# A change to a kernel

A Trainium2 kernel in Tile for eight cores. Each change is traced through the code before it is run; then its result is given, and at the end why.

## The inputs

From the reference program:

~~~python
D_MODEL = 1024
BATCH = 1
SEQ = 1024
DEPTH = 1
CHUNK = 64
Q_BLOCK = 128
N_DIFF_HEADS = 4
DIFF_HEAD_DIM = 64
ATTN_WIDTH = N_DIFF_HEADS * 2 * DIFF_HEAD_DIM
SSM_WIDTH = D_MODEL - ATTN_WIDTH
SSM_GROUP_CH = 16
SSM_GROUPS = SSM_WIDTH // SSM_GROUP_CH
SSM_STATE = 64
MIX_WIDTH = ATTN_WIDTH + SSM_WIDTH
IN_PROJ_WIDTH = 3 * ATTN_WIDTH + SSM_WIDTH
N_EXPERT_GROUPS = 4
EXPERTS_PER_GROUP = 8
N_EXPERTS = N_EXPERT_GROUPS * EXPERTS_PER_GROUP
INNER_TOP_K = 2
D_EXPERT = D_MODEL // 2
MOE_BLOCK = 128
LN_EPS = 1e-5
RMS_EPS = 1e-5
kernel_name = "hymba_style_diffattn_s5_hiermoe_deepnorm"
~~~

The reference program's inputs, by name, type and shape, before any split over the cores:

~~~text
x: bfloat16 [1, 1024, 1024]
w_in: bfloat16 [1, 1024, 2048]
lam_q1: bfloat16 [1, 64]
lam_k1: bfloat16 [1, 64]
lam_q2: bfloat16 [1, 64]
lam_k2: bfloat16 [1, 64]
subln_g: bfloat16 [1, 128]
ssm_a_re: bfloat16 [1, 32, 64]
ssm_a_im: bfloat16 [1, 32, 64]
ssm_log_dt: bfloat16 [1, 32]
ssm_b_re: bfloat16 [1, 32, 64, 16]
ssm_b_im: bfloat16 [1, 32, 64, 16]
ssm_c_re: bfloat16 [1, 32, 16, 64]
ssm_c_im: bfloat16 [1, 32, 16, 64]
ssm_d: bfloat16 [1, 32, 16]
w_glu: bfloat16 [1, 512, 512]
b_glu: bfloat16 [1, 512]
w_out: bfloat16 [1, 1024, 1024]
ln1_g: bfloat16 [1, 1024]
ln1_b: bfloat16 [1, 1024]
w_router_group: bfloat16 [1, 1024, 4]
w_router_expert: bfloat16 [1, 1024, 32]
w_exp_gate: bfloat16 [1, 32, 1024, 512]
w_exp_up: bfloat16 [1, 32, 1024, 512]
w_exp_down: bfloat16 [1, 32, 512, 1024]
ln2_g: bfloat16 [1, 1024]
ln2_b: bfloat16 [1, 1024]
~~~

## The kernel

This version passes the check below. Parts that the changes do not touch are left out, as marked.

~~~python
import math
from contextlib import ExitStack
import concourse.bass as bass
from concourse import masks, mybir
from concourse.kernels.custom_comms.operand import get_peer_info
from concourse.libnrt import PhysicalAddress, logical_to_physical_core_id
BF = mybir.dt.bfloat16
F32 = mybir.dt.float32
U32 = mybir.dt.uint32
AF = mybir.ActivationFunctionType
ALU = mybir.AluOpType
AX = mybir.AxisListType
RG = [list(range(8))]
C8 = ("core_a", "core_b", "hbm")
ALPHA = 2.0 ** 0.25
ALPHA_HI = 1.1875
ALPHA_LO = ALPHA - ALPHA_HI
LAM_INIT = 0.8 - 0.6 * math.exp(0.0)
MAGIC = 12582912.0
TWO_PI = 2.0 * math.pi
I32 = mybir.dt.int32
def input_shard_spec():
    g = (None, C8)
    return {
        "ssm_a_re": g + (None,),
        "ssm_a_im": g + (None,),
        "ssm_log_dt": g,
        "ssm_b_re": g + (None, None),
        "ssm_b_im": g + (None, None),
        "ssm_c_re": g + (None, None),
        "ssm_c_im": g + (None, None),
        "ssm_d": g + (None,),
    }
def kernel(tc, ins, outs):
# ... lines 35 to 37 left out
    with ExitStack() as top:
        E = top.enter_context
        E(nc.allow_non_contiguous_dma(reason="small parameter loads"))
        E(nc.allow_low_precision(reason="bf16 operands"))
        const = E(tc.sbuf_pool(name="const", bufs=1))
# ... lines 43 to 46 left out
        def pA():
            return psA.tile([128, 1024], F32, name="pa", tag="pa")
        def pB(shape=(128, 512), dt=F32):
            return psB.tile(list(shape), dt, name="pb", tag="pb")
        V = nc.vector
        G = nc.gpsimd
        S = nc.scalar
        _n = [0]
        pool_ = [None]
        def st(shape, dt=F32):
            _n[0] += 1
            return pool_[0].tile(list(shape), dt, name=f"sp{_n[0]}")
        def tt(o, a, b, op, eng=V):
            eng.tensor_tensor(out=o, in0=a, in1=b, op=op)
        def ts(o, a, s1, op0, s2=None, op1=None, eng=V):
            if op1 is None:
                eng.tensor_scalar(out=o, in0=a, scalar1=s1, scalar2=None, op0=op0)
            else:
                eng.tensor_scalar(out=o, in0=a, scalar1=s1, scalar2=s2, op0=op0, op1=op1)
        wout = const.tile([128, 8, 1024], BF, name="wout")
        wglu = const.tile([128, 4, 512], BF, name="wglu")
        bglu = const.tile([128, 4], BF, name="bglu")
        wrt = const.tile([128, 8, 36], BF, name="wrt")
        subg = const.tile([128, 1], BF, name="subg")
        x_own = const.tile([128, 1024], BF, name="x_own")
        lamv = const.tile([128, 4, 64], BF, name="lamv")
        lnb = const.tile([128, 2, 1024], BF, name="lnb")
        lnb2 = const.tile([128, 2, 256], BF, name="lnb2")
        Gw = wexp.tile([128, 4, 8, 512], BF, name="Gw")
        Uw = wexp.tile([128, 4, 8, 512], BF, name="Uw")
        Dw = wexp.tile([128, 4, 4, 1024], BF, name="Dw")
        hd = nc.dram_tensor("hd", [1024, 1024], BF)
        yd = nc.dram_tensor("yd", [1024, 1024], BF)
# ... lines 80 to 83 left out
        x_sb = [xp.tile([128, 1024], BF, name=f"x{t}") for t in range(8)]
        xv = ins["x"][0].rearrange("(t p) d -> t p d", p=128)
        wqk = ep.tile([128, 8, 128], BF, name="wqk")
        wv = ep.tile([128, 8, 128], BF, name="wv")
        wu = ep.tile([128, 8, 64], BF, name="wu")
        win = ins["w_in"][0].rearrange("(k p) n -> p k n", p=128)
        are = ep.tile([128, 2], BF, name="are")
        aim = ep.tile([128, 2], BF, name="aim")
        ldt = ep.tile([128, 2], BF, name="ldt")
        bre = ep.tile([128, 2, 16], BF, name="bre")
        bim = ep.tile([128, 2, 16], BF, name="bim")
        craw = ep.tile([64, 2, 64], BF, name="craw")
        dcol = ep.tile([128, 1], BF, name="dcol")
        nc.sync.dma_start(out=x_sb[0][:], in_=xv[0])
        for g2 in range(2):
            nc.sync.dma_start(out=ldt[64 * g2:64 * g2 + 64, :],
                              in_=ins["ssm_log_dt"][:, g2::2].to_broadcast([64, 2]))
        nc.sync.dma_start(out=are[:], in_=ins["ssm_a_re"][0].rearrange("(q g) p -> (g p) q", g=2))
        nc.sync.dma_start(out=aim[:], in_=ins["ssm_a_im"][0].rearrange("(q g) p -> (g p) q", g=2))
        nc.sync.dma_start(out=bre[:], in_=ins["ssm_b_re"][0].rearrange("(q g) p c -> (g p) q c", g=2))
        nc.sync.dma_start(out=bim[:], in_=ins["ssm_b_im"][0].rearrange("(q g) p c -> (g p) q c", g=2))
        nc.sync.dma_start(out=craw[:, 0], in_=ins["ssm_c_re"][0].rearrange("g c p -> (g c) p"))
        nc.sync.dma_start(out=craw[:, 1], in_=ins["ssm_c_im"][0].rearrange("g c p -> (g c) p"))
        for g2 in range(2):
            nc.sync.dma_start(out=dcol[64 * g2:64 * g2 + 64], in_=ins["ssm_d"][0].rearrange("g (c o) -> (g c) o", o=1))
        ident = const.tile([128, 128], BF, name="ident")
        masks.make_identity(nc, ident[:])
        for t in range(1, 8):
            G.dma_start(out=x_sb[t][:], in_=xv[t])
        nc.scalar.dma_start(out=wu[:], in_=win[:, :, bass.ds(pid * 64 + 1536, 64)])
        nc.scalar.dma_start(out=wqk[:, :, 0:64], in_=win[:, :, bass.ds(pid * 64, 64)])
        nc.scalar.dma_start(out=wqk[:, :, 64:128], in_=win[:, :, bass.ds(pid * 64 + 512, 64)])
        nc.sync.dma_start(out=wv[:], in_=win[:, :, bass.ds((pid >> 1) * 128 + 1024, 128)])
        nc.sync.dma_start(out=wglu[:], in_=ins["w_glu"][0].rearrange("(q a) n -> q a n", a=4))
        nc.sync.dma_start(out=bglu[:], in_=ins["b_glu"][0].rearrange("(q a) -> q a", a=4))
        for i, n in enumerate(("lam_q1", "lam_k1", "lam_q2", "lam_k2")):
            nc.sync.dma_start(out=lamv[:, i], in_=ins[n][0:1, :].to_broadcast([128, 64]))
        nc.sync.dma_start(out=subg[:], in_=ins["subln_g"][0:1, :].rearrange("o p -> p o"))
        nc.sync.dma_start(out=wrt[:, :, 0:4], in_=ins["w_router_group"][0].rearrange("(k p) n -> p k n", p=128))
        nc.sync.dma_start(out=wrt[:, :, 4:36], in_=ins["w_router_expert"][0].rearrange("(k p) n -> p k n", p=128))
        nc.sync.dma_start(out=x_own[:], in_=ins["x"][0, bass.ds(pid * 128, 128), :])
        nc.sync.dma_start(out=wout[:, 0:4], in_=ins["w_out"][0, 0:512].rearrange("(h d) n -> d h n", d=128))
        nc.sync.dma_start(out=wout[:, 4:8], in_=ins["w_out"][0, 512:1024].rearrange("(q a) n -> q a n", a=4))
        zero = const.tile([128, 256], BF, name="zero")
        nc.vector.memset(zero[:], 0.0)
        hist = []
        def bounded(i_):
            if len(hist) >= 3:
                tc.add_manual_dep(
                    i_.ins, hist[-3].ins.name,
                    mybir.DependencyInfo(mybir.DependencyClass.Sync, mybir.DependencyReason.DATA),
                    reason="bounded weight prefetch")
            hist.append(i_)
        def load(e, which):
            for dst, nm, kk in ((Gw, "w_exp_gate", 8), (Uw, "w_exp_up", 8), (Dw, "w_exp_down", 4)):
                if nm[6] in which:
                    src = ins[nm][0, bass.ds(pid + 8 * e, 1)].rearrange("o (k p) f -> p (o k) f", p=128)
                    for hf in range(2):
                        ks = slice(hf * kk // 2, (hf + 1) * kk // 2)
                        bounded(nc.sync.dma_start(out=dst[:, e, ks], in_=src[:, ks]))
        def hold(eng, e, which, src):
            for dst, nm, kk in ((Gw, "g", 8), (Uw, "u", 8), (Dw, "d", 4)):
                if nm in which:
                    for hf in range(2):
                        eng(dst[0:1, e, hf * kk // 2, 0:1], src)
        load(0, "gud")
        for i, n in enumerate(("ln1_g", "ln1_b")):
            bounded(nc.sync.dma_start(out=lnb[:, i], in_=ins[n][0:1, :].to_broadcast([128, 1024])))
        for i, n in enumerate(("ln2_g", "ln2_b")):
            nc.sync.dma_start(out=lnb2[:, i], in_=ins[n][0:1, :].rearrange("o (c f) -> o c f", c=4).to_broadcast([32, 4, 256]))
        load(1, "gud")
        mrow = const.tile([1, 128], BF, name="mrow")
        G.memset(mrow[:, 0:64], 1.0)
        G.memset(mrow[:, 64:128], 0.0)
        mneg = const.tile([1, 128], BF, name="mneg")
        G.memset(mneg[:, 0:64], 0.0)
        G.memset(mneg[:, 64:128], -30000.0)
        iota = const.tile([128, 128], F32, name="iota")
        G.iota(iota[:], pattern=[[1, 128]], base=0, channel_multiplier=0, allow_small_or_imprecise_dtypes=True)
        ares = const.tile([128, 2, 128], BF, name="ares")
        rsel = const.tile([128, 4, 2, 132], BF, name="rsel")
        G.memset(rsel[:], 0.0)
        for i, c_ in enumerate((ALPHA_HI, ALPHA_LO)):
            S.mul(ares[:, i], ident[:], 4.0 * c_)
            S.mul(rsel[:, :, i, 3:131:4], ident[:].rearrange("p (q m) -> p q m", q=4), c_)
        iota8 = const.tile([128, 128, 8], BF, name="iota8")
        G.iota(iota8[:], pattern=[[1, 128], [0, 8]], base=0, channel_multiplier=0, allow_small_or_imprecise_dtypes=True)
        eps = const.tile([128, 1], F32, name="eps")
        G.memset(eps[:], 1e-5)
        pairm = const.tile([128, 128], F32, name="pairm")
        G.memset(pairm[:], 0.25)
        G.affine_select(out=pairm[:], in_=pairm[:], pattern=[[-4, 32], [0, 4]], compare_op=ALU.is_ge, fill=0.0, base=0, channel_multiplier=1)
        G.affine_select(out=pairm[:], in_=pairm[:], pattern=[[4, 32], [0, 4]], compare_op=ALU.is_ge, fill=0.0, base=3, channel_multiplier=-1)
        nhalf = const.tile([128, 4], F32, name="nhalf")
        G.memset(nhalf[:], -0.5)
        triu = const.tile([128, 128], BF, name="triu")
        masks.make_upper_triangular(nc, triu[:], 1.0, diag=False)
        ones = const.tile([128, 128], BF, name="ones")
        G.memset(ones[:], 1.0)
        info = const.tile([128, 8, 4, 4], BF, name="info")
        G.iota(info[:, :, :, 0], pattern=[[128, 8], [0, 4]], base=0, channel_multiplier=0,
               allow_small_or_imprecise_dtypes=True)
        G.iota(info[:, :, :, 1], pattern=[[0, 8], [0, 4]], base=0, channel_multiplier=1,
               allow_small_or_imprecise_dtypes=True)
        G.memset(info[:, :, :, 2], 1.0)
        thr = const.tile([128, 4, 7], F32, name="thr")
        G.iota(thr[:], pattern=[[0, 4], [128, 7]], base=128, channel_multiplier=0, allow_small_or_imprecise_dtypes=True)
        xT = ep.tile([128, 8, 1024], BF, name="xT")
        qT = ep.tile([128, 1024], BF, name="qT")
        kT = ep.tile([128, 1024], BF, name="kT")
# ... lines 194 to 196 left out
        vA = ep.tile([128, 8, 129], BF, name="vA")
        G.memset(vA[:, :, 128:129], 1.0)
        u2 = ep.tile([128, 4, 128], BF, name="u2")
        nma = ep.tile([128, 8], BF, name="nma")
# ... lines 201 to 203 left out
        G.affine_select(out=m4[:], in_=m4[:], pattern=[[-16, 4]], compare_op=ALU.is_ge, fill=0.0, base=0, channel_multiplier=1)
        G.affine_select(out=m4[:], in_=m4[:], pattern=[[16, 4]], compare_op=ALU.is_ge, fill=0.0, base=15, channel_multiplier=-1)
# ... lines 206 to 209 left out
        def xtr(t):
            tp = pB((128, 8, 128), BF)
            for k in range(8):
                nc.tensor.transpose(tp[:, k], x_sb[t][:, k * 128:(k + 1) * 128], ident[:])
            tcs = slice(t * 128, (t + 1) * 128)
            V.tensor_copy(xT[:, 0:4, tcs], tp[:, 0:4])
            S.copy(xT[:, 4:8, tcs], tp[:, 4:8])
        def proj_u(n):
            cs = slice(n * 512, (n + 1) * 512)
            u_ps = pB((64, 512))
            for k in range(8):
                nc.tensor.matmul(u_ps[:], lhsT=wu[:, k], rhs=xT[:, k, cs], start=(k == 0), stop=(k == 7))
            upv = u_ps[:].rearrange("p (c a q) -> p q a c", a=4, q=2)
            S.copy(u2[0:64, :, n * 64:(n + 1) * 64], upv[:, 1])
            V.tensor_copy(u2[64:128, :, n * 64:(n + 1) * 64], upv[:, 0])
        def proj_qk(n):
            cs = slice(n * 512, (n + 1) * 512)
            q_ps = pB()
            for k in range(8):
                nc.tensor.matmul(q_ps[:], lhsT=wqk[:, k], rhs=xT[:, k, cs], start=(k == 0), stop=(k == 7))
            S.copy(qT[0:64, cs], q_ps[0:64])
            S.copy(kT[0:64, cs], q_ps[64:128])
        def proj_v(t4):
            v_ps = pB((128, 4, 128))
            for tt_ in range(4):
                t = t4 * 4 + tt_
                for k in range(8):
                    nc.tensor.matmul(v_ps[:, tt_], lhsT=xT[:, k, t * 128:(t + 1) * 128], rhs=wv[:, k],
                                     start=(k == 0), stop=(k == 7))
            S.copy(vA[:, t4 * 4:t4 * 4 + 4, 0:128], v_ps[:])
        def row_max(qb):
            nk = (qb + 1) * 128
            qs = slice(qb * 128, qb * 128 + 128)
            s1 = pA()
            for c0 in range(0, nk, 512):
                c1 = min(nk, c0 + 512)
                last = c1 == nk
                nc.tensor.matmul(s1[:, c0:c1], lhsT=qT[:, qs], rhs=kT[:, c0:c1], start=True, stop=not last)
                if last:
                    nc.tensor.matmul(s1[:, nk - 128:nk], lhsT=mrow[:], rhs=mneg[:], start=False, stop=True)
            V.tensor_reduce(out=nma[:, qb:qb + 1], in_=s1[:, 0:nk], axis=AX.X, op=ALU.max, negate=True)
        def max_row(t4):
            rw = pB((1, 512))
            for q4 in range(4):
                nc.tensor.matmul(rw[:, q4 * 128:q4 * 128 + 128], lhsT=nma[:, 4 * t4 + q4:4 * t4 + q4 + 1], rhs=ident[:],
                                 start=True, stop=True)
            S.copy(qT[64:65, t4 * 512:t4 * 512 + 512], rw[:])
        def scores(qb):
            nk = (qb + 1) * 128
            qs = slice(qb * 128, qb * 128 + 128)
            s2_ = pA()
            for kb in range(qb + 1):
                nc.tensor.matmul(s2_[:, kb * 128:kb * 128 + 128], lhsT=kT[:, kb * 128:kb * 128 + 128], rhs=qT[:, qs],
                                 start=True, stop=kb < qb)
            nc.tensor.matmul(s2_[:, qb * 128:nk], lhsT=mneg[:], rhs=mrow[:], start=False, stop=True)
            PT = ep2.tile([128, 1024], BF, name="PT")
            S.activation(PT[:, 0:nk], s2_[:, 0:nk], AF.Exp, scale=0.125)
            return PT
        def values(qb, PT):
            ops = pB((128, 129))
            for kb in range(qb + 1):
                nc.tensor.matmul(ops[:], lhsT=PT[:, kb * 128:kb * 128 + 128], rhs=vA[:, kb], start=(kb == 0), stop=(kb == qb))
            rs = ep2.tile([128, 1], F32, name="rs")
            V.reciprocal(rs[:], ops[:, 128:129])
            S.mul(o_all[:, qb], ops[:, 0:128], rs[:, 0:1])
        ET = mybir.EngineType
        msched = ExitStack()
        msched.enter_context(tc.manual_schedule(engines={ET.PE, ET.DVE, ET.Activation}))
        for t in range(4):
            xtr(t)
# ... lines 280 to 299 left out
        ang = ep.tile([128, 2, 2, 128], F32, name="ang")
        for gp in range(2):
            ts(ang[:, 0, gp], iota[:], tf[:, 6 + gp:7 + gp], ALU.mult)
            ts(ang[:, 1, gp], iota[:], tf[:, 6 + gp:7 + gp], ALU.mult, 0.25, ALU.add)
        angr = st([128, 2, 2, 128])
        ts(angr[:], ang[:], MAGIC, ALU.add, MAGIC, ALU.subtract)
        tt(ang[:], ang[:], angr[:], ALU.subtract)
        sc = st([128, 6])
        SINS = TWO_PI * (1.0 - 2.0e-7)
# ... lines 309 to 350 left out
        def cmul(o_re, o_im, ar, ai, br, bi, shp, eng=V):
            a, b, c, d = (ep.tile(list(shp), F32, name="cm%d" % i, tag="cm%d" % i) for i in range(4))
            tt(a[:], ar, br, ALU.mult, eng)
            tt(b[:], ai, bi, ALU.mult, eng)
            for o, sl in o_re:
                tt(o, a[sl], b[sl], ALU.subtract, eng)
            tt(c[:], ar, bi, ALU.mult, eng)
            tt(d[:], ai, br, ALU.mult, eng)
            for o, sl in o_im:
                tt(o, c[sl], d[sl], ALU.add, eng)
        ALLS = (slice(None),)
        for lo, n in ((1, 1), (1, 2), (1, 4)):
            hi = {1: 1, 2: 2, 4: 4}[n]
            shp = [128, 2, n]
            cmul([(pw[:, 0, :, hi + 1:hi + 1 + n], ALLS)], [(pw[:, 1, :, hi + 1:hi + 1 + n], ALLS)],
                 pw[:, 0, :, 1:1 + n], pw[:, 1, :, 1:1 + n],
                 pw[:, 0, :, hi:hi + 1].to_broadcast(shp), pw[:, 1, :, hi:hi + 1].to_broadcast(shp), shp)
        Bb = st([128, 2, 2, 16])
        bshp = [128, 2, 16]
# ... lines 370 to 395 left out
        def expand(X, x0, l0, src, neg_im, eng):
# ... lines 397 to 400 left out
            a, b, c, d = (ep.tile(list(eshp), F32, name="xc"[x0] + f"m{i}", tag="xc"[x0] + f"m{i}") for i in range(4))
# ... lines 402 to 422 left out
        o_all = sp.tile([128, 8, 128], BF, name="o_all")
        row_max(0)
        row_max(1)
        def pair(X, ri, gp, i):
            return X[:, ri, gp, i:i + 2].rearrange("p l c -> p (l c)")
        WBT = st([128, 2, 2, 4, 128], BF)
# ... lines 429 to 443 left out
        ta, tb, tc2, td = (ep.tile([128, 2, 128], F32, name="cm%d" % i, tag="cm%d" % i) for i in range(4))
# ... lines 445 to 479 left out
        KT = st([128, 4, 128], BF)
        S.copy(KT[:, 1:4], kps[:, 1:4].rearrange("p d y c -> p d (y c)"))
        V.scalar_tensor_tensor(out=KT[:, 0], in0=idsw[:].rearrange("p y c -> p (y c)"), scalar=dcol[:, 0:1],
                               in1=kps[:, 0].rearrange("p y c -> p (y c)"), op0=ALU.mult, op1=ALU.add)
        z_r = const.tile([128, 2, 4, 64], BF, name="z_r")
        o_r = const.tile([128, 8, 128], BF, name="o_r")
        with tc.collective(replica_groups=RG, shared_outs=[z_r[:], o_r[:]], sems=2) as cc:
# ... lines 487 to 505 left out
            zT = sp.tile([128, 8, 16, 4], BF, name="zT")
            zv = zT[:].rearrange("p s k a -> p a (s k)")
            sq = sp.tile([128, 4, 128], F32, name="sq")
# ... lines 509 to 521 left out
            lp = const.tile([128, 2, 64], F32, name="lp")
            ls = const.tile([128, 2], F32, name="ls")
            tt(lp[:], lamv[:, 0::2, :], lamv[:, 1::2, :], ALU.mult)
            V.tensor_reduce(out=ls[:], in_=lp[:], axis=AX.X, op=ALU.add)
            le = const.tile([128, 2], F32, name="le")
            S.activation(le[:], ls[:], AF.Exp)
            nlam = const.tile([128, 1], F32, name="nlam")
            tt(nlam[:], le[:, 1:2], le[:, 0:1], ALU.subtract)
            ts(nlam[:], nlam[:], -LAM_INIT, ALU.add)
            sg4 = const.tile([128, 1], F32, name="sg4")
            ts(sg4[:], subg[:], 4.0 * (1.0 - LAM_INIT), ALU.mult)
            hbglu = const.tile([128, 4], F32, name="hbglu")
# ... lines 534 to 539 left out
        sT = const.tile([128, 4, 16, 4, 2], BF, name="sT")
        for a2 in range(4):
# ... lines 542 to 544 left out
            t_g = const.tile([128, 16, 4, 2], BF, name=f"t_g{a2 % 2}", tag=f"t_g{a2 % 2}")
# ... lines 546 to 550 left out
        def pL(shape=(128, 512), dt=F32):
            return psL.tile(list(shape), dt, name="pl", tag="pl")
        def warm(n):
            wt = pL()
            for _ in range(n):
                nc.tensor.matmul(wt[:], lhsT=ident[:], rhs=wout[:, 0, 0:512], start=True, stop=True)
        late = ExitStack()
        lt = late.enter_context(tc.sbuf_pool(name="late", bufs=1, reuse_waits="tile"))
        hbf = lt.tile([128, 1024], BF, name="hbf")
        stg = ExitStack()
        lt = stg.enter_context(tc.sbuf_pool(name="stg1", bufs=1, reuse_waits="tile"))
        msched = ExitStack()
        msched.enter_context(tc.manual_schedule(engines={ET.PE, ET.DVE, ET.Activation}))
        mix = [pL() for _ in range(2)]
        for n in range(2):
            cs = slice(n * 512, n * 512 + 512)
            for i in range(2):
                nc.tensor.matmul(mix[n][:], lhsT=ares[:, i], rhs=x_own[:, cs], start=(i == 0), stop=False)
            for i in range(4, 8):
                nc.tensor.matmul(mix[n][:], lhsT=sT[:, i - 4].rearrange("p k a q -> p (k a q)"), rhs=wout[:, i, cs],
                                 start=False, stop=False)
        warm(4)
        V.tensor_copy(zero[0:1, 0:1], sT[0:1, 0, 0, 0, 0:1])
        V.memset(zero[0:1, 0:1], 0.0)
        hold(V.tensor_copy, 2, "g", sT[0:1, 0, 0, 0, 0:1])
        for t in range(4):
            nc.sync.dma_start(out=yd[t * 256:t * 256 + 256].rearrange("(p c) (a b) -> p (c a) b", p=128, a=4),
                              in_=zero[:].unsqueeze(1).to_broadcast([128, 8, 256]))
        load(2, "g")
        oc = lt.tile([128, 4, 128], F32, name="oc")
        V.scalar_tensor_tensor(out=oc[:], in0=o_r[:, 1::2], scalar=nlam[:, 0:1], in1=o_r[:, 0::2], op0=ALU.mult, op1=ALU.add)
        osq = lt.tile([128, 4, 128], F32, name="osq")
        ssum = lt.tile([128, 4], F32, name="ssum")
        for hh in range(2):
            S.activation(osq[:, hh], oc[:, hh], AF.Square, accum_out=ssum[:, hh:hh + 1])
        tt(osq[:, 2:4], oc[:, 2:4], oc[:, 2:4], ALU.mult)
        V.tensor_reduce(out=ssum[:, 2:4], in_=osq[:, 2:4], axis=AX.X, op=ALU.add)
        ts(ssum[:], ssum[:], 1.0 / 128.0, ALU.mult, 1e-5, ALU.add)
        rst = lt.tile([128, 4], F32, name="rst")
        G.tensor_tensor(out=rst[:], in0=ssum[:], in1=nhalf[:], op=ALU.pow)
        an = lt.tile([128, 4, 128], BF, name="an")
        aT = lt.tile([128, 4, 128], BF, name="aT")
        ts(an[:, 0], oc[:, 0], rst[:, 0:1], ALU.mult)
        S.mul(an[:, 2], oc[:, 2], rst[:, 2:3])
        ts(an[:, 1], oc[:, 1], rst[:, 1:2], ALU.mult)
        S.mul(an[:, 3], oc[:, 3], rst[:, 3:4])
        aps = [pL((128, 2, 128), BF) for _ in range(2)]
        for hh in (0, 2, 1, 3):
            nc.tensor.transpose(aps[hh // 2][:, hh % 2], an[:, hh], ident[:])
        ts(aT[:, 0:2], aps[0][:], sg4[:, 0:1], ALU.mult)
        S.mul(aT[:, 2:4], aps[1][:], sg4[:, 0:1])
        for n in range(2):
            for i in range(4):
                nc.tensor.matmul(mix[n][:], lhsT=aT[:, i], rhs=wout[:, i, n * 512:n * 512 + 512], start=False, stop=(i == 3))
        stt1 = lt.tile([128, 2, 6], F32, name="stt1")
        for n in range(2):
            V.bn_stats(out=stt1[:, n], in_=mix[n][:])
        mv1 = lt.tile([128, 2], F32, name="mv1")
        V.bn_aggr(out=mv1[:], in_=stt1[:].rearrange("p a b -> p (a b)"))
        rs1 = lt.tile([128, 1], F32, name="rs1")
        ts(rs1[:], mv1[:, 1:2], 16.0e-5, ALU.add)
        G.tensor_tensor(out=rs1[:], in0=rs1[:], in1=nhalf[:, 0:1], op=ALU.pow)
        nm1 = lt.tile([128, 1], F32, name="nm1")
        V.scalar_tensor_tensor(out=nm1[:], in0=mv1[:, 0:1], scalar=-1.0, in1=rs1[:], op0=ALU.mult, op1=ALU.mult)
        nb1 = lt.tile([128, 2, 512], BF, name="nb1")
        S.activation(nb1[:, 1], mix[1][:], AF.Identity, scale=rs1[:, 0:1], bias=nm1[:, 0:1])
        ts(nb1[:, 0], mix[0][:], rs1[:, 0:1], ALU.mult, nm1[:, 0:1], ALU.add)
        Wall = const.tile([128, 8, 32], BF, name="Wall")
        W32 = const.tile([128, 32], BF, name="W32")
        hdv = hd[:].rearrange("(r p) f -> p r f", p=128)
        with tc.collective(replica_groups=RG, shared_outs=[hd[:], Wall[:]], sems=2) as cc:
            sh, sw = cc.sems
            def send_h(a, b):
                return cc.remote_dma_broadcast_einops(hdv[:, :, a:b], hbf[:, a:b], remote_sem=sh, repeat="R p f -> S p R f")
            hT = lt.tile([128, 8, 128], BF, name="hT")
            ih = 0
            hps = [pL((128, 4, 128), BF) for _ in range(2)]
            for n in range(2):
                cs = slice(n * 512, n * 512 + 512)
                tt(nb1[:, n], nb1[:, n], lnb[:, 0, cs], ALU.mult)
                tt(hbf[:, cs], nb1[:, n], lnb[:, 1, cs], ALU.add)
                ih += send_h(0, 512) if n == 0 else send_h(512, 768)
                for k in range(4):
                    nc.tensor.transpose(hps[n][:, k], hbf[:, n * 512 + k * 128:n * 512 + k * 128 + 128], ident[:])
                if n == 0:
                    S.copy(hT[:, 0:4], hps[0][:])
            V.tensor_copy(hT[:, 4:8], hps[1][:])
            lps = pL((128, 36))
            for k in range(8):
                nc.tensor.matmul(lps[:], lhsT=hT[:, k], rhs=wrt[:, k], start=(k == 0), stop=(k == 7))
            warm(10)
            g8 = lt.tile([128, 8], F32, name="g8")
            G.memset(g8[:], -1e30)
            V.tensor_copy(g8[:, 0:4], lps[:, 0:4])
            gm8 = lt.tile([128, 8], F32, name="gm8")
            V.max(out=gm8[:], in_=g8[:])
            ngm = lt.tile([128, 1], F32, name="ngm")
            ts(ngm[:], gm8[:, 0:1], -1.0, ALU.mult)
            gi8 = lt.tile([128, 8], U32, name="gi8")
            V.max_index(out=gi8[:], in_max=gm8[:], in_values=g8[:])
            gif = lt.tile([128, 1], F32, name="gif")
            V.tensor_copy(gif[:], gi8[:, 0:1])
            gex = lt.tile([128, 4], F32, name="gex")
            gsum = lt.tile([128, 1], F32, name="gsum")
            S.activation(gex[:], g8[:, 0:4], AF.Exp, bias=ngm[:, 0:1], accum_out=gsum[:])
            gpen = lt.tile([128, 4], F32, name="gpen")
            ts(gpen[:], iota[:, 0:4], gif[:, 0:1], ALU.not_equal, -1e30, ALU.mult)
            elm = lt.tile([128, 4, 8], F32, name="elm")
            tt(elm[:], lps[:, 4:36].rearrange("p (g e) -> p g e", g=4), gpen[:].unsqueeze(2).to_broadcast([128, 4, 8]), ALU.add)
            em8 = lt.tile([128, 8], F32, name="em8")
            elf = elm[:].rearrange("p g e -> p (g e)")
            V.max(out=em8[:], in_=elf)
            dm = lt.tile([128, 1], F32, name="dm")
            tt(dm[:], em8[:, 1:2], em8[:, 0:1], ALU.subtract)
            de = lt.tile([128, 1], F32, name="de")
            S.activation(de[:], dm[:], AF.Exp)
            ei8 = lt.tile([128, 8], U32, name="ei8")
            V.max_index(out=ei8[:], in_max=em8[:], in_values=elf)
            eif = lt.tile([128, 2], F32, name="eif")
            V.tensor_copy(eif[:], ei8[:, 0:2])
            w1 = lt.tile([128, 1], F32, name="w1")
            V.scalar_tensor_tensor(out=w1[:], in0=de[:], scalar=1.0, in1=gsum[:], op0=ALU.add, op1=ALU.mult)
            W32b = lt.tile([128, 32], F32, name="W32b")
            ts(W32b[:], iota[:, 0:32], eif[:, 1:2], ALU.is_equal, de[:, 0:1], ALU.mult)
            V.reciprocal(w1[:], w1[:])
            W32a = lt.tile([128, 32], F32, name="W32a")
            V.scalar_tensor_tensor(out=W32a[:], in0=iota[:, 0:32], scalar=eif[:, 0:1], in1=W32b[:], op0=ALU.is_equal, op1=ALU.add)
            ts(W32[:], W32a[:], w1[:, 0:1], ALU.mult)
            iw = cc.remote_dma_broadcast_einops(Wall[:], W32[:], remote_sem=sw, repeat="R p f -> S p R f")
            ih += send_h(768, 1024)
            cc.wait_inc(sw, iw, acquire=[Wall[:]])
            cc.wait_inc(sh, ih, acquire=[hd[:]])
        lt2 = stg.enter_context(tc.sbuf_pool(name="stg2b", bufs=2, reuse_waits="tile"))
        w4 = info[:, :, :, 3]
        wmine = Wall[:].rearrange("p t (g c) -> p t g c", c=8)[:, :, :, bass.ds(pid, 1)].rearrange("p t g o -> p t (g o)")
        m4b = lt.tile([128, 9, 4], BF, name="m4b")
        G.memset(m4b[:, 8], 0.0)
        ts(m4b[:, 0:8], wmine, 0.0, ALU.is_gt)
        V.tensor_copy(w4, wmine)
        pps = pL((128, 9, 4))
        nc.tensor.matmul(pps[:], lhsT=triu[:], rhs=m4b[:], start=True, stop=False)
        for t in range(8):
            nc.tensor.matmul(pps[:, t + 1:9], lhsT=ones[:], rhs=m4b[:, t:t + 1].to_broadcast([128, 8 - t, 4]),
                             start=False, stop=(t == 7))
        pen = lt.tile([128, 8, 4], F32, name="pen")
        ts(pen[:], m4b[:, 0:8], -4000.0, ALU.mult, 4000.0, ALU.add)
        posb = lt.tile([128, 4, 8], BF, name="posb")
        tt(posb[:].rearrange("p e t -> p t e"), pen[:], pps[:, 0:8], ALU.add)
        def onehot(posc, Q):
            tt(Q[:], iota8[:], posc.unsqueeze(1).to_broadcast([128, 128, 8]), ALU.is_equal)
        def slots(infc, Q, s_):
            sl = pL((128, 4))
            for t in range(8):
                nc.tensor.matmul(sl[:], lhsT=Q[:, :, t], rhs=infc(t), start=(t == 0), stop=(t == 7))
            ig = lt.tile([128, 1], I32, name="ig" + s_)
            V.tensor_reduce(out=ig[:], in_=sl[:, 0:2], axis=AX.X, op=ALU.add)
            slc = lt.tile([128, 4], F32, name="slc" + s_)
            S.copy(slc[:], sl[:])
            return ig, slc
        def scatter_rows(slc, s_):
            iu = lt.tile([128, 1], F32, name="iu" + s_)
            ts(iu[:], slc[:, 2:3], -4096.0, ALU.mult, 4096.0, ALU.add)
            tt(iu[:], iu[:], slc[:, 0:1], ALU.add)
            isx = lt.tile([128, 1], I32, name="isx" + s_)
            tt(isx[:], iu[:], slc[:, 1:2], ALU.add)
            return isx
        def gather(xg, ig):
            G.indirect_dma_start(out=xg[:], out_offset=None, in_=hd[:], in_offset=bass.IndirectOffsetOnAxis(ap=ig[:, 0:1], axis=0))
        def fetch(xg):
            xe = lt2.tile([128, 8, 128], BF, name="xe")
            xtp = [pL((128, 4, 128), BF) for _ in range(2)]
            for k in range(8):
                nc.tensor.transpose(xtp[k // 4][:, k % 4], xg[:, k * 128:k * 128 + 128], ident[:])
            V.tensor_copy(xe[:, 0:4], xtp[0][:])
            S.copy(xe[:, 4:8], xtp[1][:])
            return xe
        def gate_up(wsel, xe, between=None):
            gp_ = pL((128, 4, 128))
            up_ = pL((128, 4, 128))
            sil = lt2.tile([128, 4, 128], F32, name="sil")
            hid = lt2.tile([128, 4, 128], BF, name="hid")
            for Wt_, pt_ in ((Gw, gp_), (Uw, up_)):
                if Wt_ is Uw:
                    S.activation(sil[:], gp_[:], AF.Silu)
                    if between:
                        between()
                for hb in range(4):
                    for k in range(8):
                        nc.tensor.matmul(pt_[:, hb], lhsT=wsel(Wt_, k, slice(hb * 128, hb * 128 + 128)), rhs=xe[:, k],
                                         start=(k == 0), stop=(k == 7))
            tt(hid[:], sil[:], up_[:], ALU.mult)
            return hid
        def down(wsel, hid, isx, slc):
            ye = lt2.tile([128, 1024], BF, name="ye")
            for n in range(2):
                cs = slice(n * 512, n * 512 + 512)
                yp = pL()
                for hb in range(4):
                    nc.tensor.matmul(yp[:], lhsT=hid[:, hb], rhs=wsel(Dw, hb, cs), start=(hb == 0), stop=(hb == 3))
                if n == 0:
                    S.mul(ye[:, cs], yp[:], slc[:, 3:4])
                else:
                    ts(ye[:, cs], yp[:], slc[:, 3:4], ALU.mult)
            G.indirect_dma_start(out=yd[:], out_offset=bass.IndirectOffsetOnAxis(ap=isx[:, 0:1], axis=0), in_=ye[:],
                                 in_offset=None, compute_op=ALU.add, bounds_check=1023, oob_is_err=False)
        Qs = [lt.tile([128, 128, 8], BF, name=f"Q{e}") for e in range(4)]
        pre = []
        onehot(posb[:, 0], Qs[0])
        for e in range(4):
            if e < 3:
                onehot(posb[:, e + 1], Qs[e + 1])
            ig, slc = slots(lambda t: info[:, t, e], Qs[e], str(e))
            xg = lt.tile([128, 1024], BF, name=f"xg{e}")
            gather(xg, ig)
            pre.append((xg, slc))
            warm(1)
        warm(2)
        xes = [fetch(pre[0][0])]
        hold(G.tensor_copy, 2, "u", pre[3][0][0:1, 0:1])
        hold(G.tensor_copy, 3, "gu", pre[3][0][0:1, 0:1])
        hold(G.tensor_copy, 2, "d", pre[3][0][0:1, 0:1])
        hold(G.tensor_copy, 3, "d", pre[3][0][0:1, 0:1])
        load(2, "u")
        load(3, "gu")
        load(2, "d")
        load(3, "d")
        isxs = [scatter_rows(pre[e][1], str(e)) for e in range(4)]
        pos4 = lt.tile([128, 8, 4], F32, name="pos4")
        tt(pos4[:], pen[:], pps[:, 0:8], ALU.add)
        rem = lt.tile([128, 8], F32, name="rem")
        G.memset(rem[:], -4000.0)
        ts(rem[:, 0:4], pps[:, 8], -128.0, ALU.add)
        nxm = lt.tile([128, 4, 7], F32, name="nxm")
        tt(nxm[:], pps[:, 8].unsqueeze(2).to_broadcast([128, 4, 7]), thr[:], ALU.is_gt)
        nxf = lt.tile([128, 1], F32, name="nxf")
        V.tensor_reduce(out=nxf[:], in_=nxm[:].rearrange("p a b -> p (a b)"), axis=AX.X, op=ALU.add)
        nxi = lt.tile([128, 1], I32, name="nxi")
        V.tensor_copy(nxi[:], nxf[:])
        wsel = [lambda W_, k, c, e=e: W_[:, e, k, c] for e in range(4)]
        hids = []
        def between(e):
            if e < 3:
                xes.append(fetch(pre[e + 1][0]))
            if e >= 1:
                down(wsel[e - 1], hids[e - 1], isxs[e - 1], pre[e - 1][1])
        for e in range(4):
            hids.append(gate_up(wsel[e], xes[e], lambda e=e: between(e)))
        down(wsel[3], hids[3], isxs[3], pre[3][1])
        msched.close()
        nx = nc.values_load(nxi[0:1, 0:1], min_val=0, max_val=28)
        with tc.If(nx > 0):
            with tc.For_i(0, nx, 1):
                rm8 = lt.tile([128, 8], F32, name="rm8")
                V.max(out=rm8[:], in_=rem[:])
                ri8 = lt.tile([128, 8], U32, name="ri8")
                V.max_index(out=ri8[:], in_max=rm8[:], in_values=rem[:])
                rif = lt.tile([128, 1], F32, name="rif")
                V.tensor_copy(rif[:], ri8[:, 0:1])
                rii = lt.tile([128, 1], I32, name="rii")
                V.tensor_copy(rii[:], rif[:])
                sel = lt.tile([128, 4], F32, name="sel")
                ts(sel[:], iota[:, 0:4], rif[:, 0:1], ALU.is_equal)
                step = lt.tile([128, 4], F32, name="step")
                ts(step[:], sel[:], -128.0, ALU.mult)
                tt(pos4[:], pos4[:], step[:].unsqueeze(1).to_broadcast([128, 8, 4]), ALU.add)
                tt(rem[:, 0:4], rem[:, 0:4], step[:], ALU.add)
                selb = sel[:].unsqueeze(1).to_broadcast([128, 8, 4])
                psl = lt.tile([128, 8, 4], F32, name="psl")
                tt(psl[:], pos4[:], selb, ALU.mult)
                px = lt.tile([128, 8], BF, name="px")
                V.tensor_reduce(out=px[:], in_=psl[:], axis=AX.X, op=ALU.add)
                wsl = lt.tile([128, 8, 4], F32, name="wsl")
                tt(wsl[:], w4, selb, ALU.mult)
                wx = lt.tile([128, 8], F32, name="wx")
                V.tensor_reduce(out=wx[:], in_=wsl[:], axis=AX.X, op=ALU.add)
                infx = lt.tile([128, 8, 4], BF, name="infx")
                V.tensor_copy(infx[:, :, 0:3], info[:, :, 0, 0:3])
                V.tensor_copy(infx[:, :, 3], wx[:])
                ereg = nc.values_load(rii[0:1, 0:1], engines=[mybir.EngineType.PE], min_val=0, max_val=3)
                Qx = lt.tile([128, 128, 8], BF, name="Qx")
                onehot(px[:], Qx)
                ig, slc = slots(lambda t: infx[:, t], Qx, "x")
                isx = scatter_rows(slc, "x")
                xgx = lt.tile([128, 1024], BF, name="xgx")
                gather(xgx, ig)
                xe = fetch(xgx)
                wx_ = lambda W_, k, c: W_[:, bass.ds(ereg, 1), k, c].rearrange("p o f -> p (o f)")
                down(wx_, gate_up(wx_, xe), isx, slc)
        stg.close()
        stg = ExitStack()
        lt = stg.enter_context(tc.sbuf_pool(name="stg3", bufs=1, reuse_waits="tile"))
        rr = [lt.tile([128, 8, 256], BF, name=f"rr{h}") for h in range(4)]
        fin = [lt.tile([128, 8, 256], BF, name=f"fin{h}") for h in range(4)]
        ob = [lt.tile([128, 256], BF, name=f"ob{h}") for h in range(4)]
        mo = [pL((128, 256)) for _ in range(4)]
        for h in range(4):
            for i in range(2):
                for c in range(4):
                    nc.tensor.matmul(mo[h][:], lhsT=rsel[:, h, i, 3 - c:131 - c], rhs=hbf[:, c * 256:c * 256 + 256],
                                     start=(i == 0 and c == 0), stop=False)
        warm(8)
        dsq = lt.tile([128, 1], F32, name="dsq")
        S.activation(dsq[:], eps[:], AF.Sqrt)
        ydv = yd[:].rearrange("(s h p) (c f) -> h (p c) s f", h=4, p=32, c=4)
        outv = out[0].rearrange("(r h p) (c f) -> h (p c) r f", h=4, p=32, c=4)
        with tc.collective(replica_groups=RG, shared_outs=[t_[:] for t_ in rr + fin], sems=8) as cc:
            inc = [cc.remote_dma_broadcast_einops(rr[h][:], ydv[h], remote_sem=cc.sems[h], rearrange="R p S f -> S p R f")
                   for h in range(4)]
            for h in range(4):
                cc.wait_inc(cc.sems[h], inc[h], acquire=[rr[h][:]])
            mv = [lt.tile([128, 3], F32, name=f"mv{h}") for h in range(4)]
            ms = [lt.tile([128, 3], F32, name=f"ms{h}") for h in range(4)]
            vr = [lt.tile([128, 1], F32, name=f"vr{h}") for h in range(4)]
            nm = [lt.tile([128, 1], F32, name=f"nm{h}") for h in range(4)]
            nb = [lt.tile([128, 256], BF, name=f"nb{h}") for h in range(4)]
            def sums(h, js):
                for j in js:
                    nc.tensor.matmul(mo[h][:], lhsT=ident[:], rhs=rr[h][:, j], start=False, stop=(j == 7))
            def stats(h):
                stt = lt.tile([128, 6], F32, name=f"stt{h}")
                V.bn_stats(out=stt[:], in_=mo[h][:])
                V.bn_aggr(out=mv[h][:, 0:2], in_=stt[:])
                tt(mv[h][:, 2:3], mv[h][:, 0:1], mv[h][:, 0:1], ALU.mult)
            def spread(h):
                sp = pL((128, 3))
                nc.tensor.matmul(sp[:], lhsT=pairm[:], rhs=mv[h][:], start=True, stop=True)
                V.tensor_copy(ms[h][:], sp[:])
                V.scalar_tensor_tensor(out=vr[h][:], in0=ms[h][:, 0:1], scalar=ms[h][:, 0:1], in1=ms[h][:, 2:3], op0=ALU.mult, op1=ALU.subtract)
                V.scalar_tensor_tensor(out=vr[h][:], in0=vr[h][:], scalar=0.0, in1=ms[h][:, 1:2], op0=ALU.min, op1=ALU.subtract)
                S.activation(vr[h][:], vr[h][:], AF.Sqrt, scale=-1.0, bias=eps[:, 0:1])
            def scale(h):
                V.reciprocal(vr[h][:], vr[h][:])
                V.scalar_tensor_tensor(out=nm[h][:], in0=ms[h][:, 0:1], scalar=-1.0, in1=vr[h][:], op0=ALU.mult, op1=ALU.mult)
                S.activation(nb[h][:], mo[h][:], AF.Identity, scale=vr[h][:, 0:1], bias=nm[h][:, 0:1])
            def affine(h):
                tt(nb[h][:], nb[h][:], lnb2[:, 0], ALU.mult)
                tt(ob[h][:], nb[h][:], lnb2[:, 1], ALU.add)
            with tc.manual_schedule(engines={ET.PE, ET.DVE, ET.Activation}):
                sums(0, range(8))
                stats(0)
# ... lines 891 to 900 left out
                affine(3)
            for arm in tc.SwitchCoreId([ET.Pool, ET.SP]):
                me = arm.logical % 8
                to = PhysicalAddress.from_phys(logical_to_physical_core_id(arm.logical - me, arm.node_id_4), node_id=arm.node_id_4)
# ... lines 905 to 909 left out
                else:
                    got = [get_peer_info(PhysicalAddress.from_phys(logical_to_physical_core_id(arm.logical + r, arm.node_id_4),
                                                                   node_id=arm.node_id_4), to).peer_dma_mask for r in range(1, 8)]
                    for h in range(4):
                        G.tensor_copy(fin[h][:, 0], ob[h][:])
                        cc.wait_inc(cc.sems[4 + h], sum(bin(m).count("1") for m in got), acquire=[fin[h][:]])
                        nc.sync.dma_start(out=outv[h], in_=fin[h][:])
        stg.close()
        late.close()
~~~

## The check

Each version is built for the chip and then run in the instruction-level simulator with its race detector on. The run must end, and the outputs must be finite and agree with the reference within bounds. A version can fail by a data race, a semaphore race, a deadlock, NaN or inf, wrong values, a read of memory that it has not written, or a refusal by the build. The simulator fills memory that was never written with NaN and refuses most reads of bytes that still belong to an earlier tile. Tile gives a tile its slot at its first write; tiles of one tag take their slots in the order in which the code first writes them, while other ready work may be reordered; a deadlock over slots is found when the kernel is built. The race detector takes semaphore waits and drains, with what follows from them, as order. Queue order serves between TensorE's matmuls and transposes, except in the row-tile case below; on another engine it does not order a compute instruction's write after an earlier compute instruction's read, whatever the distance. It also counts as data races, when nothing orders them, two engines on one PSUM bank and 32-partition quadrant, reads included; two matmuls from different row tiles of one tiling mode into one bank and quadrant; and two Pool instructions in which different Q7 cores both read or both write the same 16 partitions, the cores being counted from each operand's start partition. A wait on an engine's compute instruction covers its earlier compute instructions. Most reads of SBUF or PSUM bytes last written under another tensor's name are refused, padding included.

## Change 1, to the kernel above

~~~diff
--- before.py
+++ after.py
@@ -161,11 +161,11 @@
         iota = const.tile([128, 128], F32, name="iota")
         G.iota(iota[:], pattern=[[1, 128]], base=0, channel_multiplier=0, allow_small_or_imprecise_dtypes=True)
         ares = const.tile([128, 2, 128], BF, name="ares")
-        rsel = const.tile([128, 4, 2, 132], BF, name="rsel")
-        G.memset(rsel[:], 0.0)
+        hres = const.tile([128, 4, 256], BF, name="hres")
+        areu = const.tile([128, 2, 128], BF, name="areu")
         for i, c_ in enumerate((ALPHA_HI, ALPHA_LO)):
             S.mul(ares[:, i], ident[:], 4.0 * c_)
-            S.mul(rsel[:, :, i, 3:131:4], ident[:].rearrange("p (q m) -> p q m", q=4), c_)
+            S.mul(areu[:, i], ident[:], c_)
         iota8 = const.tile([128, 128, 8], BF, name="iota8")
         G.iota(iota8[:], pattern=[[1, 128], [0, 8]], base=0, channel_multiplier=0, allow_small_or_imprecise_dtypes=True)
         eps = const.tile([128, 1], F32, name="eps")
@@ -724,11 +724,11 @@
             V.tensor_copy(xe[:, 0:4], xtp[0][:])
             S.copy(xe[:, 4:8], xtp[1][:])
             return xe
-        def gate_up(wsel, xe, between=None):
+        def gate_up(wsel, xe, between=None, out=None):
             gp_ = pL((128, 4, 128))
             up_ = pL((128, 4, 128))
             sil = lt2.tile([128, 4, 128], F32, name="sil")
-            hid = lt2.tile([128, 4, 128], BF, name="hid")
+            hid = out or lt2.tile([128, 4, 128], BF, name="hid")
             for Wt_, pt_ in ((Gw, gp_), (Uw, up_)):
                 if Wt_ is Uw:
                     S.activation(sil[:], gp_[:], AF.Silu)
@@ -766,6 +766,9 @@
             warm(1)
         warm(2)
         xes = [fetch(pre[0][0])]
+        G.tensor_copy(hres[0:1, :, 0:1], pre[3][0][0:1, 0:4].unsqueeze(2))
+        for h in range(4):
+            nc.sync.dma_start(out=hres[:, h], in_=hbf[h * 32:h * 32 + 32, :].rearrange("p (c f) -> p c f", c=4))
         hold(G.tensor_copy, 2, "u", pre[3][0][0:1, 0:1])
         hold(G.tensor_copy, 3, "gu", pre[3][0][0:1, 0:1])
         hold(G.tensor_copy, 2, "d", pre[3][0][0:1, 0:1])
@@ -787,55 +790,65 @@
         nxi = lt.tile([128, 1], I32, name="nxi")
         V.tensor_copy(nxi[:], nxf[:])
         wsel = [lambda W_, k, c, e=e: W_[:, e, k, c] for e in range(4)]
-        hids = []
+        def next_block(s_):
+            rm8 = lt.tile([128, 8], F32, name="rm8" + s_)
+            V.max(out=rm8[:], in_=rem[:])
+            ri8 = lt.tile([128, 8], U32, name="ri8" + s_)
+            V.max_index(out=ri8[:], in_max=rm8[:], in_values=rem[:])
+            rif = lt.tile([128, 1], F32, name="rif" + s_)
+            V.tensor_copy(rif[:], ri8[:, 0:1])
+            rii = lt.tile([128, 1], I32, name="rii" + s_)
+            V.tensor_copy(rii[:], rif[:])
+            sel = lt.tile([128, 4], F32, name="sel" + s_)
+            ts(sel[:], iota[:, 0:4], rif[:, 0:1], ALU.is_equal)
+            step = lt.tile([128, 4], F32, name="step" + s_)
+            ts(step[:], sel[:], -128.0, ALU.mult)
+            tt(pos4[:], pos4[:], step[:].unsqueeze(1).to_broadcast([128, 8, 4]), ALU.add)
+            tt(rem[:, 0:4], rem[:, 0:4], step[:], ALU.add)
+            selb = sel[:].unsqueeze(1).to_broadcast([128, 8, 4])
+            psl = lt.tile([128, 8, 4], F32, name="psl" + s_)
+            tt(psl[:], pos4[:], selb, ALU.mult)
+            px = lt.tile([128, 8], BF, name="px" + s_)
+            V.tensor_reduce(out=px[:], in_=psl[:], axis=AX.X, op=ALU.add)
+            wsl = lt.tile([128, 8, 4], F32, name="wsl" + s_)
+            tt(wsl[:], w4, selb, ALU.mult)
+            infx = lt.tile([128, 8, 4], BF, name="infx" + s_)
+            V.tensor_copy(infx[:, :, 0:3], info[:, :, 0, 0:3])
+            V.tensor_reduce(out=infx[:, :, 3], in_=wsl[:], axis=AX.X, op=ALU.add)
+            Qx = lt.tile([128, 128, 8], BF, name="Qx" + s_)
+            onehot(px[:], Qx)
+            ig, slc = slots(lambda t: infx[:, t], Qx, "x" + s_)
+            xgx = lt.tile([128, 1024], BF, name="xgx" + s_)
+            gather(xgx, ig)
+            return xgx, scatter_rows(slc, "x" + s_), slc, rii
+        def wdyn(rii):
+            ereg = nc.values_load(rii[0:1, 0:1], engines=[ET.PE], min_val=0, max_val=3)
+            return lambda W_, k, c: W_[:, bass.ds(ereg, 1), k, c].rearrange("p o f -> p (o f)")
+        hids, more = [], []
         def between(e):
             if e < 3:
                 xes.append(fetch(pre[e + 1][0]))
             if e >= 1:
                 down(wsel[e - 1], hids[e - 1], isxs[e - 1], pre[e - 1][1])
+            if e == 1:
+                more.append(next_block(""))
         for e in range(4):
             hids.append(gate_up(wsel[e], xes[e], lambda e=e: between(e)))
-        down(wsel[3], hids[3], isxs[3], pre[3][1])
+        xgx, isxx, slcx, rii = more[0]
+        xex = fetch(xgx)
         msched.close()
         nx = nc.values_load(nxi[0:1, 0:1], min_val=0, max_val=28)
+        hidx = lt2.tile([128, 4, 128], BF, name="hid")
         with tc.If(nx > 0):
-            with tc.For_i(0, nx, 1):
-                rm8 = lt.tile([128, 8], F32, name="rm8")
-                V.max(out=rm8[:], in_=rem[:])
-                ri8 = lt.tile([128, 8], U32, name="ri8")
-                V.max_index(out=ri8[:], in_max=rm8[:], in_values=rem[:])
-                rif = lt.tile([128, 1], F32, name="rif")
-                V.tensor_copy(rif[:], ri8[:, 0:1])
-                rii = lt.tile([128, 1], I32, name="rii")
-                V.tensor_copy(rii[:], rif[:])
-                sel = lt.tile([128, 4], F32, name="sel")
-                ts(sel[:], iota[:, 0:4], rif[:, 0:1], ALU.is_equal)
-                step = lt.tile([128, 4], F32, name="step")
-                ts(step[:], sel[:], -128.0, ALU.mult)
-                tt(pos4[:], pos4[:], step[:].unsqueeze(1).to_broadcast([128, 8, 4]), ALU.add)
-                tt(rem[:, 0:4], rem[:, 0:4], step[:], ALU.add)
-                selb = sel[:].unsqueeze(1).to_broadcast([128, 8, 4])
-                psl = lt.tile([128, 8, 4], F32, name="psl")
-                tt(psl[:], pos4[:], selb, ALU.mult)
-                px = lt.tile([128, 8], BF, name="px")
-                V.tensor_reduce(out=px[:], in_=psl[:], axis=AX.X, op=ALU.add)
-                wsl = lt.tile([128, 8, 4], F32, name="wsl")
-                tt(wsl[:], w4, selb, ALU.mult)
-                wx = lt.tile([128, 8], F32, name="wx")
-                V.tensor_reduce(out=wx[:], in_=wsl[:], axis=AX.X, op=ALU.add)
-                infx = lt.tile([128, 8, 4], BF, name="infx")
-                V.tensor_copy(infx[:, :, 0:3], info[:, :, 0, 0:3])
-                V.tensor_copy(infx[:, :, 3], wx[:])
-                ereg = nc.values_load(rii[0:1, 0:1], engines=[mybir.EngineType.PE], min_val=0, max_val=3)
-                Qx = lt.tile([128, 128, 8], BF, name="Qx")
-                onehot(px[:], Qx)
-                ig, slc = slots(lambda t: infx[:, t], Qx, "x")
-                isx = scatter_rows(slc, "x")
-                xgx = lt.tile([128, 1024], BF, name="xgx")
-                gather(xgx, ig)
-                xe = fetch(xgx)
-                wx_ = lambda W_, k, c: W_[:, bass.ds(ereg, 1), k, c].rearrange("p o f -> p (o f)")
-                down(wx_, gate_up(wx_, xe), isx, slc)
+            gate_up(wdyn(rii), xex, out=hidx)
+        down(wsel[3], hids[3], isxs[3], pre[3][1])
+        with tc.If(nx > 0):
+            down(wdyn(rii), hidx, isxx, slcx)
+            with tc.If(nx > 1):
+                with tc.For_i(1, nx, 1):
+                    xgx, isxx, slcx, rii = next_block("l")
+                    wx_ = wdyn(rii)
+                    down(wx_, gate_up(wx_, fetch(xgx)), isxx, slcx)
         stg.close()
         stg = ExitStack()
         lt = stg.enter_context(tc.sbuf_pool(name="stg3", bufs=1, reuse_waits="tile"))
@@ -845,10 +858,8 @@
         mo = [pL((128, 256)) for _ in range(4)]
         for h in range(4):
             for i in range(2):
-                for c in range(4):
-                    nc.tensor.matmul(mo[h][:], lhsT=rsel[:, h, i, 3 - c:131 - c], rhs=hbf[:, c * 256:c * 256 + 256],
-                                     start=(i == 0 and c == 0), stop=False)
-        warm(8)
+                nc.tensor.matmul(mo[h][:], lhsT=areu[:, i], rhs=hres[:, h], start=(i == 0), stop=False)
+        warm(20)
         dsq = lt.tile([128, 1], F32, name="dsq")
         S.activation(dsq[:], eps[:], AF.Sqrt)
         ydv = yd[:].rearrange("(s h p) (c f) -> h (p c) s f", h=4, p=32, c=4)
~~~

### Trace

1. Hunks in order.
 - Constants: `rsel` (2112 bytes per partition) goes; `hres` [128,4,256] BF (2048) and `areu` [128,2,128] BF (512) come.
 - `gate_up` gains `out`.
 - After `fetch(pre[0][0])`: one Pool copy into `hres` and four sync DMAs `hbf` to `hres`.
 - The overflow body becomes `next_block(s_)`, run once inside `between(1)` and again in the loop with suffix "l"; `wx` goes.
 - `xex` is fetched before `msched.close()`. `hidx` is made, written in a first `If`; `down(wsel[3])` follows; a second `If` holds the down of the extra block and the loop from 1.
 - Residual: `mo[h]` gets two matmuls in place of eight, then `warm(20)`.

2. Is the residual the same number? Old: `rsel[k,h,i,3+4m]` is nonzero for k = 32h+m, and slice `3-c:131-c` moves it to column 4m+c, so row 4m+c received c_ times `hbf[32h+m, 256c:256c+256]`. New: the DMA source `hbf[h*32:h*32+32]` as [32,4,256] streams p, then c, then f, into 128 rows of 256, so row 4p+c holds the same piece. `areu[:, i]` is c_ times the identity. h=0 takes rows 0-31, h=3 rows 96-127. The values agree. `start=(i == 0)` covers all 256 columns of `mo[h]`, and `sums` adds later with `stop=(j == 7)`.

3. Is that DMA legal? The SBUF source takes partitions from dim 0 (32), with c and f inside the row. The destination is 128 partitions by 256, as in the `lnb2` load, whose source also has shape [32,4,256]. The Trainium skill's DMA page warns of a non-leading dim stepping whole partitions; neither side does. Both outer sizes, 32 and 128, divide by 16, giving two source rows and eight destination rows per engine, which correspond.

4. Who writes `hres` before it is read? `G.tensor_copy(hres[0:1, :, 0:1], ...)` has shape [1,4,1] on both sides, from `xg3` columns 0-3, written by the gather of e=3. The four DMAs then overwrite every row. Tile orders the copy, the DMAs and the matmuls through `hres`. `hbf` lives in `late`, closed only at the end, and is complete before `send_h(768, 1024)`. The sync queue waits here for gather 3, which depends on earlier `Qs`, `slots` and `hd`; none of those needs a weight load queued behind. No cycle.

5. Could `between(1)` knot the `pl` slots? First writes there run: `gp_`(1), read by Silu; two `xtp`; two `yp`; `sl`; then `up_`(1). At `sl`, every earlier one has readers already placed ahead of it on ACT and DVE. PE waits for `Qx` from DVE; DVE's preceding items are the `xe` copy, the `ye` half and the `next_block` arithmetic, none of which needs `up_`. `pps` was last read for `pos4`, `rem` and `nxm`, before this. The cycle does not form. The count of `psL` is left out, but at most the same rotating tiles are live.

6. Inputs of `next_block`: `rem`, `pos4`, `w4`, `info`, `iota` are all written before `between` runs. First trip: `rem[0:4]` is count minus 128, at least -128, and columns 4-7 are -4000, so the index is 0 to 3. `px` is position minus 128 for the chosen expert. If `nx` is 0, no chosen position reaches 128, `px` has no value in 0..127, `Qx` is all zero, `sl` is 0, `ig` 0 (row 0 is gathered, finite) and `isx` 4096. Nothing later uses the altered `pos4` and `rem`, as both Ifs are skipped. With counts 300,0,0,0, `nx`=2: the first block covers 128-255 and the loop `For_i(1, nx, 1)` runs once for 256-299. Counts agree with the old loop.

7. `V.tensor_reduce(out=infx[:, :, 3], ...)` now accumulates to a BF output. Does a low-precision check object? `nc.allow_low_precision` is entered for the whole kernel, and three of the four terms are zero, so the BF weight passes through exactly.

8. Two-slot `lt2` tags.
 - `hid`: hid0 slot 0, hid1 slot 1, hid2 slot 0, hid3 slot 1. `hidx` needs hid2's slot; `down(2)` is in `between(3)`, before. hid3 still waits for `down(wsel[3])`, but sits in the other slot. The loop's `hid` then takes hid3's, after that down.
 - `xe`: xex is fifth and takes xe2's slot, whose last reader is `gate_up(2)`. The loop's takes xe3's.
 - `sil` is local to each call; `ye` is freed by its scatter.
 None holds a tile whose reader comes after a blocked writer.

9. `hidx` across two Ifs: is it read unwritten? Both use `nx > 0` and `nx` is not changed between, so write and read run together. `tile()` is called once, outside, and both Ifs use that one tile. `hid = out or ...` depends on the truth of a tile object, not on printed code; no sign that it is false. `wdyn(rii)` loads the expert's register anew in each If, so that register crosses no branch. `rii` (suffix "") is not rewritten: the loop uses `riil`.

10. `yd` order: the scatters of e=0..3, the extra block and the loop all go through `yd[:]`, tracked by Tile; moving `down(3)` between Ifs changes only the order. Each token meets this core's experts in one group at most once, and unused slots carry 4096, beyond `bounds_check=1023`. For the loop, `pos4` and `rem` reads and writes are all on DVE under Tile's dependencies.

11. Space: const grows 448 bytes. `stg1` grows by `Qxl` 2048, `xgxl` 2048 and small tiles near 0.7 KiB. Printed const plus weights is near 141 KB, `late` and the stages near 53 KB, against 208 KiB. It fits. The earlier `ep` peak cannot be formed, but grows only 448 bytes.

12. `warm(20)` writes one own `pl` tile with `start=True`, from `ident` and `wout`, both in const. It opens no group in `mo`. `areu` is made by `S.mul` from `ident`, as `ares` is. No use of `rsel` remains in the printed lines.

13. Weighing: no fault followed to an end. The riskiest access is `hidx`, written in one `If` and read in another; the one tile used by both, the equal condition and the freed hid2 slot close it. Some doubt remains over how the builder treats tiles that span conditional blocks. The forecast is a pass.

Verdict before the run: it passes the check (chance of passing: 77 in 100).

### Result

The version passed the check.

## Why change 1 passed

A near version deadlocked:

~~~text
concourse.bass_interp.DeadlockException: Deadlock detected!
Tile rii_1937 (needed by I-1918, BassTileConditionalBlock from kernel.py::847) is waiting for a slot of tag 'rii' (without tag= or offset=, a tile's tag is its name) of pool 'stg1' (bufs=1); all of that tag's slots are held by rii_1507.
If the tiles on a line above must be live at the same time, raise bufs= for their tag or give some of them another tag.
Core 0 deadlocked waiting for tile slot rii_1937 (space=SB, bytes=4096, tag=Some("rii_stg1_1013")) in instruction I-1918
~~~

From that version to this one:

~~~diff
--- before.py
+++ after.py
@@ -791,35 +791,35 @@
         V.tensor_copy(nxi[:], nxf[:])
         wsel = [lambda W_, k, c, e=e: W_[:, e, k, c] for e in range(4)]
-        def next_block():
-            rm8 = lt.tile([128, 8], F32, name="rm8")
+        def next_block(s_):
+            rm8 = lt.tile([128, 8], F32, name="rm8" + s_)
             V.max(out=rm8[:], in_=rem[:])
-            ri8 = lt.tile([128, 8], U32, name="ri8")
+            ri8 = lt.tile([128, 8], U32, name="ri8" + s_)
             V.max_index(out=ri8[:], in_max=rm8[:], in_values=rem[:])
-            rif = lt.tile([128, 1], F32, name="rif")
+            rif = lt.tile([128, 1], F32, name="rif" + s_)
             V.tensor_copy(rif[:], ri8[:, 0:1])
-            rii = lt.tile([128, 1], I32, name="rii")
+            rii = lt.tile([128, 1], I32, name="rii" + s_)
             V.tensor_copy(rii[:], rif[:])
-            sel = lt.tile([128, 4], F32, name="sel")
+            sel = lt.tile([128, 4], F32, name="sel" + s_)
             ts(sel[:], iota[:, 0:4], rif[:, 0:1], ALU.is_equal)
-            step = lt.tile([128, 4], F32, name="step")
+            step = lt.tile([128, 4], F32, name="step" + s_)
             ts(step[:], sel[:], -128.0, ALU.mult)
             tt(pos4[:], pos4[:], step[:].unsqueeze(1).to_broadcast([128, 8, 4]), ALU.add)
             tt(rem[:, 0:4], rem[:, 0:4], step[:], ALU.add)
             selb = sel[:].unsqueeze(1).to_broadcast([128, 8, 4])
-            psl = lt.tile([128, 8, 4], F32, name="psl")
+            psl = lt.tile([128, 8, 4], F32, name="psl" + s_)
             tt(psl[:], pos4[:], selb, ALU.mult)
-            px = lt.tile([128, 8], BF, name="px")
+            px = lt.tile([128, 8], BF, name="px" + s_)
             V.tensor_reduce(out=px[:], in_=psl[:], axis=AX.X, op=ALU.add)
-            wsl = lt.tile([128, 8, 4], F32, name="wsl")
+            wsl = lt.tile([128, 8, 4], F32, name="wsl" + s_)
             tt(wsl[:], w4, selb, ALU.mult)
-            infx = lt.tile([128, 8, 4], BF, name="infx")
+            infx = lt.tile([128, 8, 4], BF, name="infx" + s_)
             V.tensor_copy(infx[:, :, 0:3], info[:, :, 0, 0:3])
             V.tensor_reduce(out=infx[:, :, 3], in_=wsl[:], axis=AX.X, op=ALU.add)
-            Qx = lt.tile([128, 128, 8], BF, name="Qx")
+            Qx = lt.tile([128, 128, 8], BF, name="Qx" + s_)
             onehot(px[:], Qx)
-            ig, slc = slots(lambda t: infx[:, t], Qx, "x")
-            xgx = lt.tile([128, 1024], BF, name="xgx")
+            ig, slc = slots(lambda t: infx[:, t], Qx, "x" + s_)
+            xgx = lt.tile([128, 1024], BF, name="xgx" + s_)
             gather(xgx, ig)
-            return xgx, scatter_rows(slc, "x"), slc, rii
+            return xgx, scatter_rows(slc, "x" + s_), slc, rii
         def wdyn(rii):
             ereg = nc.values_load(rii[0:1, 0:1], engines=[ET.PE], min_val=0, max_val=3)
@@ -832,5 +832,5 @@
                 down(wsel[e - 1], hids[e - 1], isxs[e - 1], pre[e - 1][1])
             if e == 1:
-                more.append(next_block())
+                more.append(next_block(""))
         for e in range(4):
             hids.append(gate_up(wsel[e], xes[e], lambda e=e: between(e)))
@@ -847,5 +847,5 @@
             with tc.If(nx > 1):
                 with tc.For_i(1, nx, 1):
-                    xgx, isxx, slcx, rii = next_block()
+                    xgx, isxx, slcx, rii = next_block("l")
                     wx_ = wdyn(rii)
                     down(wx_, gate_up(wx_, fetch(xgx)), isxx, slcx)
~~~

The riskiest place is the second use of `next_block`. Its first call, in `between(1)`, makes an `rii` that is still needed late: `wdyn(rii)` loads it in both `If` blocks, and `isxx` and `slcx` are read by `down(wdyn(rii), hidx, isxx, slcx)` in the second. The loop calls `next_block` again inside that same second `If`. `lt` is then the pool `stg1` with `bufs=1`, where a tile's name is its tag.

What keeps it right is `name="rii" + s_` and its fellows, with `next_block("")` outside and `next_block("l")` in the loop: two tags, two slots. The near version called `next_block()` twice under one name. The build then stopped: `rii_1937`, needed by a `BassTileConditionalBlock`, waited for the one slot of tag 'rii', held by `rii_1507`. By the diff's line numbers, line 847 of the message is `with tc.If(nx > 1):`, inside the second `If`. An `If` is scheduled as one unit, so that inner block likely needed its tile's slot before it could start, while the old tile, last read just ahead of it in the enclosing `If`, was likely not released before that `If` ended. The rule is the message's own: tiles live at the same time need more bufs or another tag.

`hid` and `xe` keep shared tags, but come from `lt2` with `bufs=2`; their older holders (hid3, xe3) are last read before the second `If`.

On a chip. No chip run of this version is shown, and a pass in the simulator leaves that open.

The trace in hindsight. The forecast was right. Step 9 noted the deciding suffix: `rii` "is not rewritten: the loop uses `riil`", but treated it as a matter of values, not of a slot held across the conditional block. Step 8 asked the slot question only of `lt2` tags and never of `stg1`, whose `bufs=1` is where the near version broke. The order in step 5, with `up_`(1) first written after `sl`, follows the code. Step 1's 2112, 2048 and 512 bytes and step 11's growth of 448 recount correctly. Step 5 rested on the unprinted `psL` count and step 9 on a guess about `out or`; step 11's totals count only printed tiles. The pass settles for the build the doubt about tiles spanning conditional blocks.

To carry over. When a loop body inside a Tile `If` is also run once ahead of it, check each `bufs=1` name under which both runs make a tile: if the first run's tile is still read inside that `If`, the second needs its own tag or the tag more bufs.
